# A change to a kernel

A Trainium2 kernel in raw Bass. Each change is traced through the code before it is run; then its result is given, and at the end why.

## The inputs

From the reference program:

~~~python
D_MODEL = 1024
BATCH = 1
SEQ = 512
DEPTH = 1
DEC_BATCH = 8
DEC_SEQ = 8
PAST_LEN = 4096
PAGE_SIZE = 128
N_BRANCH = 4
BR_WIDTH = D_MODEL // 2
SGU_GROUPS = 4
SGU_CHUNK = 128
SGU_GDIM = BR_WIDTH // SGU_GROUPS
LRU_HEADS = 4
LRU_HDIM = BR_WIDTH // LRU_HEADS
CONV_W = 4
LRU_C = 8.0
POOL_WINDOWS = (2, 4, 8, 16)
POOL_GROUPS = len(POOL_WINDOWS)
POOL_GDIM = BR_WIDTH // POOL_GROUPS
POOL_BUF = max(POOL_WINDOWS) - 1
HG_HEADS = 4
HG_DK = BR_WIDTH // HG_HEADS
HG_DV = BR_WIDTH // HG_HEADS
HG_CHUNK = 64
N_MEM = 256
X_HEADS = 4
X_HDIM = D_MODEL // X_HEADS
N_EXPERTS = 16
N_GROUPS = 4
EXPERTS_PER_GROUP = N_EXPERTS // N_GROUPS
TOP_K = 2
D_EXPERT = D_MODEL // 2
DN_ALPHA = (2 * DEPTH) ** 0.25
DN_BETA = (8 * DEPTH) ** -0.25
LN_EPS = 1e-5
RMS_EPS = 1e-6
SPLIT_POINTS = tuple(BR_WIDTH * k for k in range(1, 10))
IN_WIDTH = 9 * BR_WIDTH + N_BRANCH * D_MODEL
kernel_name = 'hybrid_gated_sgu_rglru_pool_hgrn2_moe_step'
~~~

The reference program's inputs, by name, type and shape:

~~~text
x_prompt: float32 [1, 512, 1024]
x_sample: float32 [8, 8, 1024]
mem_prompt: float32 [1, 256, 1024]
cache_mem_k: float32 [1, 8, 256, 4, 256]
cache_mem_v: float32 [1, 8, 256, 4, 256]
state_conv: float32 [1, 8, 3, 512]
state_rglru: float32 [1, 8, 512]
state_pool: float32 [1, 8, 15, 512]
state_hgrn: float32 [1, 8, 4, 128, 128]
ln_in_g: float32 [1024]
ln_in_b: float32 [1024]
w_in: float32 [1, 1024, 8704]
b_in: float32 [1, 8704]
sgu_ln_g: float32 [1, 512]
sgu_ln_b: float32 [1, 512]
sgu_w: float32 [1, 4, 128, 128]
sgu_b: float32 [1, 4, 128]
conv_w: float32 [1, 4, 512]
conv_b: float32 [1, 512]
lru_wr: float32 [1, 4, 128, 128]
lru_br: float32 [1, 512]
lru_wi: float32 [1, 4, 128, 128]
lru_bi: float32 [1, 512]
lru_lambda: float32 [1, 512]
pool_w: float32 [1, 4, 128, 128]
pool_b: float32 [1, 512]
pool_scale: float32 [1, 512]
hgrn_lb: float32 [1, 512]
hgrn_norm_g: float32 [1, 128]
w_branch: float32 [1, 4, 512, 1024]
w_out: float32 [1, 1024, 1024]
x_wq: float32 [1, 1024, 1024]
x_wk: float32 [1, 1024, 1024]
x_wv: float32 [1, 1024, 1024]
x_wo: float32 [1, 1024, 1024]
ln_g: float32 [1, 3, 1024]
ln_b: float32 [1, 3, 1024]
router_w: float32 [1024, 16]
router_b: float32 [16]
e_wg: float32 [1, 16, 1024, 512]
e_wu: float32 [1, 16, 1024, 512]
e_wd: float32 [1, 16, 512, 1024]
~~~

## The kernel

This version passes the check below. Parts that the changes do not touch are left out, as marked.

~~~python
from contextlib import ExitStack
import numpy as np
import concourse.bass as bass
from concourse import mybir
F32 = mybir.dt.float32
I32 = mybir.dt.int32
ALU = mybir.AluOpType
ACT = mybir.ActivationFunctionType
AX = mybir.AxisListType.X
D = 1024
W = 512
TP = 512
NSEQ, LSEQ = 8, 8
TS = NSEQ * LSEQ
T = TP + TS
P = 128
KD = D // P
KW = W // P
TILES = [P] * (TP // P) + [TS]
NT = len(TILES)
HALF = T // 2
PP = HALF * 2 - TP
PH = HALF - PP
# ... lines 24 to 72 left out
def psum_schedule():
    uses, count = {}, [0] * 8
    def add(name, bank):
        uses[name] = (bank, count[bank])
        count[bank] += 1
# ... lines 78 to 91 left out
    merge_base = None
    for step in mixer_steps():
        if step[0] == "merge":
            merge_base = merge_base or list(count)
# ... lines 96 to 135 left out
    return uses, merge_base, moe_base
# ... lines 137 to 139 left out
    return out
def mixer_steps():
    steps = [("z", "i", t, 0) for t in range(NT)]
    steps += [("z", g, h, n) for h in range(KW) for g in ("q", "f") for n in range(2)]
    rest = [("z", g, j, n) for g, j in z_units() for n in range(1 if g == "v" else 2)]
    own = [("hgrn", what, h) for h in range(KW) for what in ["prep", "keys", "state", "diag"]
           + [f"lev{n}" for n in range(len(LEVELS) + 2)] + ["out", "norm"]]
    while rest or own:
        if own:
            steps.append(own.pop(0))
        if rest:
            steps.append(rest.pop(0))
    units = [("merge", i, u) for i in range(PEEL) for u in range(16)]
    def merge(count):
        for _ in range(count):
# ... lines 155 to 173 stand in the diff
        steps.append(("sgu", "out", j))
    merge(len(units))
    steps.append(("states",))
    return steps
def step_units(step):
    if step[0] == "z":
        return [f"{step[1]}{step[2]}_{step[3]}"]
    if step[0] == "hgrn":
        what, h = step[1], step[2]
        if what == "keys":
            return [f"kdT{h}", f"kdS{h}"]
        if what == "state":
            return [f"U{h}", f"US{h}a", f"US{h}b"]
        if what == "diag":
            return [f"L{h}d", f"M{h}d"]
# ... lines 189 to 200 left out
    if step[1] != "product":
        return []
    return [f"{name}{step[2]}" for name in {"pool": ("pp", "ps"), "lru": ("rp", "ip", "rs"), "sgu": ("gp", "gs")}[step[0]]]
def weight_plan():
# ... lines 205 to 211 left out
    before = len(plan)
    plan += [(f"merge{i}_{k}", 1, f"mp{i}_{MERGE_LAST[k]}" if i < PEEL else None) for i in range(4) for k in range(6)]
# ... lines 214 to 217 left out
    for n, (name, dmas, last) in enumerate(plan):
        landed[n % RING] += 16 * dmas
        out.append((name, n % RING, landed[n % RING], last))
# ... lines 221 to 223 left out
def trunk(nc, x_p, x_s, mem, ck, cv, st_conv, st_h, st_pool, st_hg, ln_in_g, ln_in_b, w_in, b_in, sgu_g, sgu_b_ln,
# ... lines 225 to 227 left out
    uses, merge_base, moe_base = psum_schedule()
    steps = mixer_steps()
# ... lines 230 to 235 left out
    with ExitStack() as ctx:
        base = 16512
        def place(name, at, shape, dtype=F32):
            size = int(np.prod(shape[1:]))
            assert base + 4 * (at + size) <= 229344, name
            return nc.alloc_sbuf_tensor_at(name, shape, dtype, offset=base + 4 * at, align_bytes=4)
        def sem(name):
            return ctx.enter_context(nc.semaphore(name))
# ... lines 244 to 246 left out
        mer = place("mer", 26112, [P, KD, T])
        q_all = place("q_all", 26112, [P, KW, T])
        f_all = place("f_all", 28416, [P, KW, T])
        v_tok = place("v_tok", 30720, [P, NT, W])
        i_tok = place("i_tok", 33280, [P, NT, W])
        lng = place("lng", 35840, [P, D])
        lnb = place("lnb", 36864, [P, D])
        s_old = place("s_old", 35840, [P, NSEQ, P])
        s_new = place("s_new", 36864, [P, NSEQ, P])
        cst = place("cst", 37888, [P, C_N])
        pc = place("pc", 40520, [P, 120])
        wr = place("wr", 40640, [P, KW, P])
        wi = place("wi", 41152, [P, KW, P])
        wp = place("wp", 41664, [P, KW, P])
        swT = place("swT", 42176, [P, KW, P])
        sbT = place("sbT", 42688, [P, KW, TS])
        x_tok = place("x_tok", 42944, [P, NT, D])
        tmp = place("tmp", 42944, [P, 6, T])
# ... lines 265 to 270 stand in the diff
        bias_v = place("bias_v", 51628, [P, W])
        vm = place("vm", 52140, [P, 4, P])
        pst = place("pst", 52652, [P, KW, NSEQ * POOL_BUF])
        h0 = place("h0", 53132, [P, KW, NSEQ])
        mem_tok = place("mem_tok", 16896, [P, 2, D])
        memT = place("memT", 18944, [P, KD, NMEM])
        par = place("par", 20992, [P, P])
        raw_pool = place("raw_pool", 21120, [P, W])
        raw_conv = place("raw_conv", 21632, [P, W])
        raw_h = place("raw_h", 22144, [P, W])
        raw_sw = place("raw_sw", 22656, [P, KW, P])
        raw_sb = place("raw_sb", 23168, [P, KW, TS])
        k_stage = place("k_stage", 30720, [P, 2, D])
        v_stage = place("v_stage", 32768, [P, 2, D])
        small = place("small", 53164, [P, 44])
        st_out = place("st_out", 30720, [P, 3, W])
# ... lines 287 to 291 left out
        gate = place("gate", 33280, [P, 2, HALF])
        prod = place("prod", 33856, [P, 2, HALF])
# ... lines 294 to 328 left out
        bank = [ctx.enter_context(nc.psum_tensor(f"bank{b}", [P, 512], F32)) for b in range(8)]
        full = [sem(f"bank{b}_full") for b in range(8)]
        free = [sem(f"bank{b}_free") for b in range(8)]
        passed = sem("loop_wait_passed")
        landed = [sem(f"ring{k}_landed") for k in range(RING)]
        def acquire(eng, name):
            b, n = uses[name]
            if n:
                eng.wait_ge(free[b], n)
            return bank[b], full[b]
# ... lines 339 to 341 left out
        def plain_wait(eng, semaphore, value):
# ... lines 343 to 351 left out
        def arrived(eng, name):
            b, n = uses[name]
            eng.wait_ge(full[b], n + 1)
            return bank[b], free[b]
# ... lines 356 to 365 left out
        hg_vm, hg_sub, hg_exp, hg_x, hg_att, hg_rs, hg_done = (
# ... lines 367 to 373 left out
        v_normed, st_cols, sgu_done = sem("spatial_values_normed"), sem("state_columns"), sem("sgu_done")
        mer_add = sem("merge_added")
# ... lines 376 to 400 left out
        def _(sp):
            sp.dma_start(mem_tok[:], mem[0].rearrange("(m p) n -> p m n", p=P)).then_inc(mem_landed, 16)
            def slot_free(n):
                if n >= RING:
                    last = chunks[n - RING][3]
                    if last is None:
# ... lines 407 to 409 left out
                        sp.wait_ge(full[b], merge_base[b] + 8 * i + u // 2 + 1)
# ... lines 411 to 457 left out
            with sp.Fori(PEEL + 1, 4) as i:
                for k in range(6):
                    u = MERGE_LAST[k]
                    b = 2 + u % 2
                    loop_wait(sp, full[b], i * 8 + (merge_base[b] - 8 + u // 2 + 1))
# ... lines 463 to 498 left out
        def _(act):
            seen = [0]
            def link(ins):
                seen[0] += 1
                ins.then_inc(act_step, 1)
                act.wait_ge(act_step, seen[0])
# ... lines 505 to 534 left out
            def z_out(step):
                _, g, j, half = step
# ... lines 537 to 547 left out
                at = half * HALF
                if g == "xb":
                    if half == 0:
                        act.activation(xpad[:, j, 3:3 + HALF], ps[:, 0:HALF], fn, bias=b).then_inc(fr, 1)
                    else:
                        act.activation(xpad[:, j, 3 + HALF:3 + TP], ps[:, 0:PH], fn, bias=b)
                        dst = xpad[:, j, 3 + TP:].rearrange("p (b t) -> p b t", b=NSEQ)[:, :, 3:]
                        act.activation(dst, ps[:, PH:HALF].rearrange("p (b t) -> p b t", b=NSEQ), fn, bias=b).then_inc(fr, 1)
# ... lines 556 to 558 left out
                act.activation(dst[:, at:at + HALF], ps[:, 0:HALF], fn, bias=b).then_inc(fr, 1)
            def hgrn(what, h):
                if what == "prep":
                    if h:
                        act.wait_ge(hg_done, h)
# ... lines 564 to 566 left out
                    for half in range(2):
                        released(act, f"f{h}_{half}")
                    act.activation(tmp[:, 3], f, ACT.Sigmoid, scale=-1.0)
                    link(act.activation(tmp[:, 1], f, ACT.Abs))
                    link(act.activation(tmp[:, 1], tmp[:, 1], ACT.Exp, scale=-1.0))
                    act.activation(tmp[:, 4], tmp[:, 1], ACT.Ln, bias=small[:, 33:34]).then_inc(hg_ln, 1)
                elif what == "keys":
                    act.wait_ge(hg_b, h + 1)
                    act.activation(tmp[:, 1], tmp[:, 0], ACT.Exp).then_inc(hg_e, 1)
                    act.wait_ge(hg_d, h + 1)
                    act.activation(tmp[:, 4], tmp[:, 4], ACT.Exp).then_inc(hg_k, 1)
                    copy_out(f"kdT{h}", kdT[:, 0:4, :], (0, 512))
                    copy_out(f"kdS{h}", kdT[0:TS, 4, :], (0, P), TS)
                elif what.startswith("lev") and int(what[3:]) < len(LEVELS):
# ... lines 581 to 583 left out
                    e = tmp[:, 1 if int(what[3:]) % 2 == 0 else 4, 0:size]
                    act.activation(e, e, ACT.Exp).then_inc(hg_exp, 1)
                elif what == "out":
                    for name, a, b in ((f"OP{h}", 0, TP), (f"OS{h}", TP, T)):
                        ps, fr = arrived(act, name)
                        act.activation(tmp[:, 1, a:b], ps[:, 0:b - a], ACT.Copy)
                        act.activation(tmp[:, 4, a:b], ps[:, 0:b - a], ACT.Square).then_inc(fr, 1)
                elif what == "norm":
                    for name, a, b in ((f"SP{h}", 0, TP), (f"SS{h}", TP, T)):
                        ps, fr = arrived(act, name)
                        act.activation(tmp[:, 4, a:b], ps[:, 0:b - a], ACT.Ln, bias=small[:, 32:33],
                                       scale=1.0 / P).then_inc(fr, 1)
                    released(act, f"SP{h}")
                    released(act, f"SS{h}")
                    act.activation(tmp[:, 4], tmp[:, 4], ACT.Exp, scale=-0.5).then_inc(hg_rs, 1)
            def released(eng, name):
                b, n = uses[name]
                eng.wait_ge(free[b], n + 1)
            def lru(what, j):
                if what == "scan":
                    act.wait_ge(lr_m, j + 1)
# ... lines 605 to 610 stand in the diff
                    act.wait_ge(lr_u, 1)
                    act.activation(small[:, 20:24], small[:, 8:12], ACT.Ln).then_inc(lr_l, 1)
                for name, row, dst in ((f"rp{j}", PAR_BR, 1), (f"ip{j}", PAR_BI, 2)):
                    ps, fr = arrived(act, name)
                    act.activation(tmp[:, dst, 0:TP], ps[:, :], ACT.Sigmoid, bias=pc[:, row + j:row + j + 1]).then_inc(fr, 1)
                ps, fr = arrived(act, f"rs{j}")
                act.activation(tmp[:, 1, TP:T], ps[:, 0:TS], ACT.Sigmoid, bias=pc[:, PAR_BR + j:PAR_BR + j + 1])
                act.activation(tmp[:, 2, TP:T], ps[:, TS:2 * TS], ACT.Sigmoid,
                               bias=pc[:, PAR_BI + j:PAR_BI + j + 1]).then_inc(fr, 1)
                for name in (f"rp{j}", f"ip{j}", f"rs{j}"):
                    released(act, name)
                act.wait_ge(lr_c0, 2)
                link(act.activation(tmp[:, 3], tmp[:, 1], ACT.Exp, scale=pc[:, 109 + j:110 + j]))
                act.activation(tmp[:, 1], tmp[:, 1], ACT.Tanh, scale=pc[:, 113 + j:114 + j]).then_inc(lr_a, 1)
            def merge_unit(wait, i, u):
                d = (u // 4) * 2 + (u % 4) // 2
                b = u % 2
                wait(act, full[b], i * 8 + (merge_base[b] + u // 2 + 1))
                wait(act, free[2 + b], i * 8 + (merge_base[2 + b] + u // 2))
                col = i * (-8) + (PAR_BIN + GZ * KW + 8 * 3 + d)
                act.activation(gate[:, b, :], bank[b][:, 0:HALF], ACT.Sigmoid,
                               bias=pc[:, bass.ds(col, 1)]).then_inc(free[b], 1)
            for step in steps:
                if step[0] == "z":
                    z_out(step)
                elif step[0] == "hgrn":
                    hgrn(step[1], step[2])
                elif step[0] == "lru":
                    lru(step[1], step[2])
                elif step[0] == "merge":
                    if step == ("merge", 0, 0):
                        act.wait_ge(hg_done, KW)
                    merge_unit(plain_wait, step[1], step[2])
                elif step == ("sgu", "norm", 0):
# ... lines 645 to 647 left out
                elif step[0] == "states":
                    for k, (name, rows) in enumerate((("oc", 36), ("op", 120), ("oq", 15))):
                        copy_out(name, st_out[0:rows, k, :], (0, 512), rows)
            with act.Fori(PEEL, 4) as i:
                for u in range(16):
                    merge_unit(loop_wait, i, u)
# ... lines 654 to 660 left out
            for c in range(4):
                for n in range(4):
                    copy_out(f"q{c}{n}", qT[:, 2 * c + n // 2, (n % 2) * HALF:(n % 2) * HALF + HALF], (0, HALF))
# ... lines 664 to 691 left out
            def turn_rows(n_expr, u):
                loop_wait(act, full[2], n_expr + (moe_base[2] + 1))
                act.activation(xgT[:, u, 0:4, :], bank[2][:, :].rearrange("p (a b) -> p a b", a=4), ACT.Copy).then_inc(free[2], 1)
            act.wait_ge(full[2], moe_base[2] + 1)
            act.activation(xgT[:, 0, 0:4, :], bank[2][:, :].rearrange("p (a b) -> p a b", a=4), ACT.Copy).then_inc(free[2], 1)
# ... lines 697 to 699 left out
            with act.Fori(0, MOE_T // 2) as i:
                for u in range(2):
                    with act.If(i * 2 + u < used):
                        n = i * 2 + u
                        loop_wait(act, full[0], i * 2 + (moe_base[0] + u + 1))
                        act.activation(hs[:, u, :], bank[0][:, :], ACT.Silu).then_inc(free[0], 1)
                        turn_rows(i * 2 + (u + 1), 1 - u)
                        loop_wait(act, full[4], i * 2 + (moe_base[4] + u + 1))
                        act.activation(hT[:, u], bank[4][:, :].rearrange("p (a b) -> p a b", a=4), ACT.Copy).then_inc(free[4], 1)
                        loop_wait(act, full[5], i * 2 + (moe_base[5] + u + 1))
                        loop_wait(act, ys_stored[u], i * 16 + 16)
                        act.activation(y_out[:, u, 0:512], bank[5][:, :], ACT.Copy).then_inc(free[5], 1)
                        loop_wait(act, free[5], i * 2 + (moe_base[5] + u + 1))
                        loop_wait(act, free[6], i * 2 + (moe_base[6] + u + 1))
# ... lines 714 to 719 left out
        def _(pe):
# ... lines 721 to 723 left out
            def released(name):
                b, n = uses[name]
                pe.wait_ge(free[b], n + 1)
# ... lines 727 to 788 left out
            def z_mm(step):
                _, g, j, half = step
# ... lines 791 to 804 left out
                for k in range(KD):
                    m = mm(ps[:, 0:HALF], slot_k8(slot)[:, k, at:at + P], xT[:, k, half * HALF:half * HALF + HALF],
                           k == 0, k == KD - 1)
                m.then_inc(fu, 1)
            def hgrn(what, h):
                hc = slice(P * h, P * h + P)
                if what == "keys":
                    pe.wait_ge(hg_kd, h + 1)
                    ps, fu = acquire(pe, f"kdT{h}")
                    for c in range(4):
                        m = pe.transpose(ps[:, P * c:P * c + P], tmp[:, 4, P * c:P * c + P], ident)
                    m.then_inc(fu, 1)
                    ps, fu = acquire(pe, f"kdS{h}")
                    pe.transpose(ps[0:TS, 0:P], tmp[:, 4, TP:T], ident).then_inc(fu, 1)
                elif what == "state":
# ... lines 820 to 832 left out
                elif what == "diag":
                    pe.wait_ge(hg_ln, h + 1)
                    for half in range(2):
                        released(f"q{h}_{half}")
                    level(f"L{h}d", f"M{h}d", tmp[:, 3], q_all[:, h])
                elif what.startswith("lev"):
                    n = int(what[3:]) - 1
                    if 0 <= n < len(LEVELS):
                        pe.wait_ge(hg_x, len(LEVELS) * h + n + 1)
                        x = tmp[:, 2 if n % 2 == 0 else 5]
                        level(f"L{h}{n}", f"M{h}{n}" if LEVELS[n] <= 4 else None, x, x)
                elif what == "out":
# ... lines 845 to 861 left out
                elif what == "norm":
# ... lines 863 to 866 left out
                    mm(ps[:, :], ones, tmp[:, 4, 0:TP], True, True).then_inc(fu, 1)
                    ps, fu = acquire(pe, f"SS{h}")
                    mm(ps[:, 0:TS], ones, tmp[:, 4, TP:T], True, True).then_inc(fu, 1)
# ... lines 870 to 882 left out
            def merge_unit(wait, i, u):
                d, half, gk, pk = (u // 4) * 2 + (u % 4) // 2, u % 2, (1, 2, 4, 5)[u // 4], (0, 3)[u // 8]
                for k in (gk, pk):
                    s = (first_merge + k) % RING
                    wait(pe, landed[s], i * 16 + (chunk[f"merge0_{k}"][1]))
                wait(pe, free[half], i * 8 + (merge_base[half] + u // 2))
                g_w = slot_k8((first_merge + gk) % RING)
                for k in range(KD):
                    m = mm(bank[half][:, 0:HALF], g_w[:, k, P * (d % 2):P * (d % 2) + P],
                           xT[:, k, half * HALF:half * HALF + HALF], k == 0, k == KD - 1)
                m.then_inc(full[half], 1)
                wait(pe, free[2 + half], i * 8 + (merge_base[2 + half] + u // 2))
                p_w = slot_k4((first_merge + pk) % RING)
                for k in range(KW):
                    rhs = ob[:, bass.ds(3 - i, 1), k, half * HALF:half * HALF + HALF].rearrange("p a n -> p (a n)")
                    m = mm(bank[2 + half][:, 0:HALF], p_w[:, k, P * (d % 4):P * (d % 4) + P], rhs, k == 0, k == KW - 1)
                m.then_inc(full[2 + half], 1)
            for step in steps:
                if step[0] == "z":
                    z_mm(step)
                elif step[0] == "hgrn":
                    hgrn(step[1], step[2])
                elif step[0] == "merge":
                    if step[2] == 0:
                        if step[1] == 0:
                            pe.wait_ge(hg_done, KW)
                        else:
                            for j in range(KW):
                                released(f"pp{j}")
                                released(f"ps{j}")
                    merge_unit(plain_wait, step[1], step[2])
                elif step[0] != "states" and step[1] != "product":
                    pass
                elif step[0] == "pool":
                    j = step[2]
                    pe.wait_ge(ld_small, 16 * SMALL_LOADS)
                    pe.wait_ge(pl_d, j + 1)
                    both(wp[:, j, :], ob[:, 2, j], (f"pp{j}", f"ps{j}"))
# ... lines 921 to 927 stand in the diff
                    mm(ps[:, :], wi[:, j, :], x[:, 0:TP], True, True).then_inc(fu, 1)
                    ps, fu = acquire(pe, f"rs{j}")
                    mm(ps[:, 0:TS], wr[:, j, :], x[:, TP:T], True, True)
                    mm(ps[:, TS:2 * TS], wi[:, j, :], x[:, TP:T], True, True).then_inc(fu, 1)
                elif step[0] == "sgu":
                    j = step[2]
                    pe.wait_ge(v_normed, NT + 2)
                    ps, fu = acquire(pe, f"gp{j}")
                    for c in range(4):
                        m = mm(ps[:, P * c:P * c + P], v_tok[:, c, P * j:P * j + P], swT[:, j, :], True, True)
                    m.then_inc(fu, 1)
                    ps, fu = acquire(pe, f"gs{j}")
                    mm(ps[:, 0:TS], v_tok[0:TS, 4, P * j:P * j + P], sbT[0:TS, j, :], True, True).then_inc(fu, 1)
                elif step[0] == "states":
                    pe.wait_ge(st_cols, KW * 2)
                    for name, src, rows in (("oc", lambda j: att_m[:, 36 * j:36 * j + 36], 36),
                                            ("op", lambda j: att[:, 135 * j + 15:135 * j + 135], 120),
                                            ("oq", lambda j: att[:, 135 * j:135 * j + 15], 15)):
                        ps, fu = acquire(pe, name)
                        for j in range(KW):
                            m = pe.transpose(ps[0:rows, P * j:P * j + P], src(j), ident)
                        m.then_inc(fu, 1)
            pe.wait_ge(sgu_done, KW)
            with pe.Fori(PEEL, 4) as i:
                for u in range(16):
                    merge_unit(loop_wait, i, u)
            def token_major(name, x, w, t):
                rows = TILES[t]
                for s in range(2):
                    ps, fu = acquire(pe, f"{name}{t}{'ab'[s]}")
                    for c in range(2):
                        slot = arrived_chunk(f"{w}{2 * s + c}")
                        for k in range(KD):
# ... lines 961 to 967 stand in the diff
                turn_tokens("yT", x_tok, t, ln_out, NT + t + 1)
            for t in range(NT):
                released(f"yT{t}a")
                released(f"yT{t}b")
            for c in range(4):
                slot = arrived_chunk(f"wq{c}")
                for n in range(4):
                    ps, fu = acquire(pe, f"q{c}{n}")
                    for k in range(KD):
                        m = mm(ps[:, 0:HALF], slot_k8(slot)[:, k, P * (n // 2):P * (n // 2) + P],
                               xT[:, k, (n % 2) * HALF:(n % 2) * HALF + HALF], k == 0, k == KD - 1)
                    m.then_inc(fu, 1)
            k_use, v_use = [0, 0], [0, 0]
            def turn_keys(item):
                if item == ITEMS or not attention_item(item)[3]:
# ... lines 983 to 1073 left out
            def turn_gathered(u):
                for s in range(2):
                    for e in range(4):
                        c = 4 * s + e
                        m = pe.transpose(bank[2 + s][:, P * e:P * e + P], xg[:, u, P * c:P * c + P], ident)
                    m.then_inc(full[2 + s], 1)
            pe.wait_ge(xg_landed[0], 16)
            pe.wait_ge(free[2], moe_base[2])
            pe.wait_ge(free[3], moe_base[3])
            turn_gathered(0)
            used = tiles_used(pe)
            with pe.Fori(0, MOE_T // 2) as i:
                for u in range(2):
                    with pe.If(i * 2 + u < used):
                        loop_wait(pe, free[2], i * 2 + (moe_base[2] + u + 1))
                        loop_wait(pe, free[3], i * 2 + (moe_base[3] + u + 1))
                        for g in range(2):
                            loop_wait(pe, free[g], i * 2 + (moe_base[g] + u))
                            for c in range(2):
# ... lines 1093 to 1095 left out
                                for k in range(KD):
                                    m = mm(bank[g][:, 256 * c:256 * c + 256], xgT[:, u, k, :], w[:, k, :], k == 0, k == KD - 1)
# ... lines 1098 to 1100 left out
                        loop_wait(pe, free[1], i * 2 + (moe_base[1] + u + 1))
                        loop_wait(pe, free[4], i * 2 + (moe_base[4] + u))
                        for e in range(4):
                            m = pe.transpose(bank[4][:, P * e:P * e + P], hs[:, u, P * e:P * e + P], ident)
                        m.then_inc(full[4], 1)
                        loop_wait(pe, free[4], i * 2 + (moe_base[4] + u + 1))
                        for s in range(2):
                            k6 = 6 * u + 4 + s
                            loop_wait(pe, free[5 + s], i * 2 + (moe_base[5 + s] + u))
                            loop_wait(pe, mlanded[k6], i * 16 + (moe_landed[k6] + 16))
                            w = mring[:, k6, :].rearrange("p (k n) -> p k n", k=KW)
                            for k in range(KW):
                                m = mm(bank[5 + s][:, :], hT[:, u, k, :], w[:, k, :], k == 0, k == KW - 1)
                            m.then_inc(full[5 + s], 1)
        @block.vector
        def _(dve):
            seen = [0]
            def link(ins):
                seen[0] += 1
                ins.then_inc(dve_step, 1)
                dve.wait_ge(dve_step, seen[0])
            def released(name):
                b, n = uses[name]
                dve.wait_ge(free[b], n + 1)
# ... lines 1125 to 1144 left out
            def norm_tiles(get, g, b, done, before=None):
                first = n_ln[0]
                for t in range(NT + 1):
# ... lines 1148 to 1151 left out
                    if t:
                        norm_apply(first + t - 1, get(t - 1), g, b, TILES[t - 1], done)
# ... lines 1154 to 1158 left out
            def hgrn(what, h):
                b, e1, x2, kk, e4, x5 = (tmp[:, n] for n in range(6))
# ... lines 1161 to 1168 left out
                elif what == "keys":
# ... lines 1170 to 1175 left out
                    for half in range(2):
                        released(f"q{h}_{half}")
# ... lines 1178 to 1182 left out
                elif what == "state":
# ... lines 1184 to 1210 left out
                elif what == "diag":
# ... lines 1212 to 1217 left out
                elif what.startswith("lev"):
# ... lines 1219 to 1244 left out
                    if n >= 2:
                        l = n - 2
                        parts = [(f"L{h}{l}", 0, TP, (4, P), P)]
                        if LEVELS[l] <= 4:
                            parts.append((f"M{h}{l}", TP, T, (1, TS), TS))
# ... lines 1250 to 1262 left out
                elif what == "norm":
                    dve.wait_ge(hg_rs, h + 1)
                    for half in range(2):
                        released(f"go{h}_{half}")
                    link(dve.scalar_tensor_tensor(e1, e1, pc[:, PAR_NG:PAR_NG + 1], e4, ALU.mult, ALU.mult))
                    o = ob[:, 3, h, :]
                    dve.tensor_tensor(o, o, e1, ALU.mult).then_inc(hg_done, 1)
            LP, LS = POOL_BUF + TP, POOL_BUF + LSEQ
            def pool(what, j):
# ... lines 1272 to 1278 left out
                if what != "window":
# ... lines 1280 to 1284 left out
                    lo = 2 * h - 1
                    dst = csum[:, n % 2, :]
                    link(dve.tensor_tensor(dst[:, lo:], src[:, lo:], src[:, lo - h:LP + NSEQ * LS - h], ALU.add))
                    src = dst
                def prompt(t):
                    return t[:, POOL_BUF:LP]
                def samples(t):
                    return t[:, LP:].rearrange("p (b t) -> p b t", b=NSEQ)[:, :, POOL_BUF:]
                w = 1.0 / WINDOWS[j]
                link(dve.scalar_tensor_tensor(o[:, 0:TP], prompt(src), w, prompt(c), ALU.mult, ALU.subtract))
                dve.scalar_tensor_tensor(o[:, TP:T].rearrange("p (b t) -> p b t", b=NSEQ), samples(src), w, samples(c),
                                         ALU.mult, ALU.subtract)
                link(dve.tensor_tensor(small[:, 0:16], src[:, POOL_BUF:POOL_BUF + 16],
                                       cst[:, C_RC + 16 * j:C_RC + 16 * j + 16], ALU.mult))
                link(dve.tensor_tensor(o[:, 0:16], small[:, 0:16], c[:, POOL_BUF:POOL_BUF + 16], ALU.subtract))
                dve.tensor_copy(att[:, 135 * j:135 * j + 15], c[:, LP - 15:LP]).then_inc(st_cols, 1)
# ... lines 1301 to 1307 stand in the diff
                    dve.tensor_tensor(small[:, 0:4], small[:, 28:32], lam, ALU.max).then_inc(lr_c0, 1)
                    dve.wait_ge(lr_y, 1)
                    dve.tensor_scalar(small[:, 8:12], small[:, 4:8], 1.0, None, ALU.add).then_inc(lr_u, 1)
                    dve.wait_ge(lr_u, 1)
                    link(dve.tensor_scalar(small[:, 12:16], small[:, 8:12], -1.0, None, ALU.add))
                    link(dve.tensor_scalar(small[:, 16:20], small[:, 12:16], 0.0, None, ALU.is_equal))
                    link(dve.tensor_tensor(small[:, 12:16], small[:, 12:16], small[:, 16:20], ALU.add))
                    link(dve.reciprocal(small[:, 12:16], small[:, 12:16]))
                    dve.wait_ge(lr_l, 1)
                    link(dve.tensor_tensor(small[:, 20:24], small[:, 20:24], small[:, 16:20], ALU.add))
                    link(dve.tensor_tensor(small[:, 20:24], small[:, 20:24], small[:, 4:8], ALU.mult))
                    link(dve.tensor_tensor(small[:, 20:24], small[:, 20:24], small[:, 12:16], ALU.mult))
                    link(dve.scalar_tensor_tensor(small[:, 20:24], small[:, 28:32], 0.0, small[:, 20:24], ALU.max, ALU.add))
                    dve.tensor_scalar(pc[:, 109:113], small[:, 20:24], -LRU_C, None, ALU.mult)
                    dve.tensor_scalar(pc[:, 113:117], small[:, 20:24], LRU_C, None, ALU.mult).then_inc(lr_c0, 1)
                xs = xpad[:, j, 3 + TP:].rearrange("p (b t) -> p b t", b=NSEQ)
                for half in range(2):
                    released(f"xb{j}_{half}")
                released("cst")
                dve.wait_ge(zeroed, 4)
                dve.wait_ge(pl_d, KW)
                xo = x[:, TP:T].rearrange("p (b t) -> p b t", b=NSEQ)
                def cw(k):
                    return pc[:, PAR_CW + KW * k + j:PAR_CW + KW * k + j + 1]
                cb = pc[:, PAR_CB + j:PAR_CB + j + 1]
                dve.tensor_scalar(x[:, 0:TP], xpad[:, j, 0:TP], cw(0), cb, ALU.mult, ALU.add)
                link(dve.tensor_scalar(xo, xs[:, :, 0:LSEQ], cw(0), cb, ALU.mult, ALU.add))
                for k in range(1, CONV_W):
                    dve.scalar_tensor_tensor(x[:, 0:TP], xpad[:, j, k:k + TP], cw(k), x[:, 0:TP], ALU.mult, ALU.add)
                    ins = dve.scalar_tensor_tensor(xo, xs[:, :, k:k + LSEQ], cw(k), xo, ALU.mult, ALU.add)
                    if k < CONV_W - 1:
                        link(ins)
                ins.then_inc(lr_xc, 1)
                dve.tensor_copy(att_m[:, 36 * j:36 * j + 3], xpad[:, j, TP:TP + 3])
# ... lines 1342 to 1356 stand in the diff
                dve.tensor_tensor(g[:, TP:T:LSEQ], g[:, TP:T:LSEQ], small[:, 0:8], ALU.add)
                link(dve.tensor_tensor(a, a, cst[:, C_RL:C_RL + T], ALU.mult))
                link(dve.tensor_tensor_scan(hh, a, g, 0.0, ALU.mult, ALU.add))
                dve.tensor_copy(att_m[:, 36 * j + 27:36 * j + 28], hh[:, TP - 1:TP])
                dve.tensor_copy(att_m[:, 36 * j + 28:36 * j + 36], hh[:, TP + LSEQ - 1:T:LSEQ]).then_inc(st_cols, 1)
                for half in range(2):
                    released(f"yg{j}_{half}")
                o = ob[:, 1, j]
                link(dve.tensor_tensor(o, o, hh, ALU.mult))
            def sgu(what, j):
                if what == "norm":
                    dve.wait_ge(biased, 2 * NT)
                    dve.wait_ge(ld_rows, 32 + 48)
                    norm_tiles(lambda t: v_tok[0:TILES[t], t, :], sg_g, sg_b, v_normed)
                    released("sgw")
                    released("wbd")
                    dve.tensor_tensor(swT[:], swT[:], cview(C_TRI, P, (KW, P)), ALU.mult).then_inc(v_normed, 1)
                    dve.tensor_tensor(sbT[0:TS], sbT[0:TS], cview(C_TRI, TS, (KW, TS)), ALU.mult).then_inc(v_normed, 1)
                if what != "out":
                    return
                t0 = tmp[:, 0]
                row = sgu_rows[:, P * j:P * j + P]
                ps, fr = arrived(dve, f"gp{j}")
                dve.tensor_tensor(t0[:, 0:TP].rearrange("p (a c) -> p a c", c=P),
                                  ps[:, :].rearrange("p (a c) -> p a c", c=P),
                                  row.unsqueeze(1).to_broadcast([P, 4, P]), ALU.add).then_inc(fr, 1)
                ps, fr = arrived(dve, f"gs{j}")
                dve.tensor_tensor(t0[:, TP:T].rearrange("p (a c) -> p a c", c=LSEQ),
                                  ps[:, 0:TS].rearrange("p (a c) -> p a c", c=LSEQ),
                                  row[:, 0:LSEQ].unsqueeze(1).to_broadcast([P, NSEQ, LSEQ]), ALU.add).then_inc(fr, 1)
                released(f"gp{j}")
                released(f"gs{j}")
                for half in range(2):
# ... lines 1390 to 1404 stand in the diff
                    hgrn(step[1], step[2])
# ... lines 1406 to 1412 stand in the diff
                    sgu(step[1], step[2])
            with dve.Fori(PEEL, 4) as i:
                for u in range(16):
                    merge_unit(loop_wait, i, u)
            def freed(name, ins):
                b, n = uses[name]
                ins.then_inc(free[b], 1)
                dve.wait_ge(free[b], n + 1)
            def residual(name, t):
                rows = TILES[t]
                for s in range(2):
                    ps, _ = arrived(dve, f"{name}{t}{'ab'[s]}")
                    x = x_tok[0:rows, t, 512 * s:512 * s + 512]
                    freed(f"{name}{t}{'ab'[s]}", dve.scalar_tensor_tensor(x, x, ALPHA, ps[0:rows, :], ALU.mult, ALU.add))
            def tile_of(t):
                return x_tok[0:TILES[t], t, :]
            dve.wait_ge(ld_x, 32 * NT)
# ... lines 1430 to 1467 left out
            names = ("score", "select", "first", "second", "scratch", "chosen", "weight", "combine", "slot", "equal")
# ... lines 1469 to 1482 left out
            sel, fst, snd = by(arr["select"], 4), by(arr["first"], 4), by(arr["second"], 4)
# ... lines 1484 to 1486 left out
            link(dve.scalar_tensor_tensor(arr["scratch"], arr["first"], -1e30, arr["select"], ALU.mult, ALU.add))
# ... lines 1488 to 1492 left out
            link(dve.tensor_tensor(arr["chosen"], arr["first"], arr["second"], ALU.add))
# ... lines 1494 to 1556 left out
            dve.tensor_copy(xgT[:, 0, 4:8, :], bank[3][:, :].rearrange("p (a b) -> p a b", a=4)).then_inc(free[3], 1)
            used = tiles_used(dve)
            with dve.Fori(0, MOE_T // 2) as i:
                for u in range(2):
                    with dve.If(i * 2 + u < used):
                        loop_wait(dve, full[1], i * 2 + (moe_base[1] + u + 1))
                        loop_wait(dve, free[0], i * 2 + (moe_base[0] + u + 1))
                        dve.tensor_tensor(hs[:, u, :], hs[:, u, :], bank[1][:, :], ALU.mult).then_inc(free[1], 1)
                        loop_wait(dve, full[3], i * 2 + (moe_base[3] + u + 2))
                        dve.tensor_copy(xgT[:, 1 - u, 4:8, :], bank[3][:, :].rearrange("p (a b) -> p a b", a=4)).then_inc(free[3], 1)
                        loop_wait(dve, full[6], i * 2 + (moe_base[6] + u + 1))
                        loop_wait(dve, ys_stored[u], i * 16 + 16)
                        dve.tensor_copy(y_out[:, u, 512:1024], bank[6][:, :]).then_inc(free[6], 1)
# ... lines 1570 to 1583 left out
        def _(pool):
# ... lines 1585 to 1620 left out
            for (st, out, k) in ((k_stage, o_mk, 3), (v_stage, o_mv, 7)):
                for c in range(k - 3, k + 1):
                    b, n = uses[f"kv{c}"]
                    pool.wait_ge(free[b], n + 1)
                pool.dma_start(out[0, 0].rearrange("(m p) h d -> p m (h d)", p=P), st[:]).then_inc(kv_stored, 16)
            def released(name):
                b, n = uses[name]
                pool.wait_ge(free[b], n + 1)
            def add_bias(buf, rows, name):
                pool.wait_ge(ld_bias, 32)
                for t in range(NT):
                    released(f"{name}{t}_0")
                    v = buf[0:TILES[t], t, :]
                    pool.tensor_tensor(v, v, rows[0:TILES[t]], ALU.add).then_inc(biased, 1)
            add_bias(i_tok, bias_i, "i")
            for h in range(KW):
                if h:
                    b, n = uses[f"OS{h - 1}"]
                    pool.wait_ge(full[b], n + 1)
                else:
                    pool.wait_ge(ln_out, NT)
                pool.dma_start(s_old[:], st_hg[0, :, h].rearrange("b k v -> k b v")).then_inc(s0_landed, 16)
                released(f"U{h}")
                pool.dma_start(o_hg_p[0, 0, h], s_pr[:, 3, :]).then_inc(hg_stored, 16)
                released(f"US{h}a")
# ... lines 1646 to 1652 stand in the diff
                    pool.memset(cpad[:, j, 0:POOL_BUF], 0.0)
                else:
                    pool.wait_ge(pl_d, j - 1)
                for half in range(2):
                    released(f"c{j}_{half}")
                released("pst")
                c = cpad[:, j % 2]
                cs = c[:, LP:].rearrange("p (b t) -> p b t", b=NSEQ)
                pool.tensor_copy(c[:, POOL_BUF:LP], ob[:, 2, j, 0:TP])
                pool.tensor_copy(cs[:, :, 0:POOL_BUF], pst[:, j, :].rearrange("p (b t) -> p b t", b=NSEQ))
                pool.tensor_copy(cs[:, :, POOL_BUF:], ob[:, 2, j, TP:T].rearrange("p (b t) -> p b t", b=NSEQ)).then_inc(pl_pad, 1)
            add_bias(v_tok, bias_v, "v")
            pool.wait_ge(hg_stored, 32 * KW)
            pool.wait_ge(biased, 2 * NT)
            load_rows(sg_g[:], sgu_g[0])
            load_rows(sg_b[:], sgu_b_ln[0])
# ... lines 1669 to 1671 left out
            for name in ("oc", "op", "oq"):
                released(name)
            outs = ((o_conv_p[0, 0], st_out[0:3, 0, :]), (o_conv_s[0].rearrange("b t c -> (b t) c"), st_out[3:27, 0, :]),
                    (o_h_p[0], st_out[27:28, 0, :]), (o_h_s[0], st_out[28:36, 0, :]),
                    (o_pool_s[0].rearrange("b t c -> (b t) c"), st_out[0:120, 1, :]), (o_pool_p[0, 0], st_out[0:15, 2, :]))
            for dst, src in outs:
                pool.dma_start(dst, src).then_inc(out_stored, 16)
            pool.wait_ge(sgu_done, KW)
            pool.wait_ge(v_normed, NT + 2)
            for t in range(NT):
                pool.dma_start(x_tok[0:TILES[t], t, :], x0_d[P * t:P * t + TILES[t], :]).then_inc(ld_x, 16)
            load_rows(lng[:], ln_g[0, 0])
            load_rows(lnb[:], ln_b[0, 0])
            pool.wait_ge(ld_x, 32 * NT)
            spare = MOE_T - MOE_MIN
            pool.dma_start(ys_d[MOE_MIN * P:].rearrange("(t p) n -> p t n", p=P),
# ... lines 1688 to 1694 stand in the diff
                item = loads[n]
                kset = attention_item(item)[2]
                if n >= 2:
                    before = loads[n - 2] if n > 2 else 3
                    b, use = uses[f"O{before}b" if values else f"KT{loads[n - 2]}_3"]
                    pool.wait_ge(full[b], use + 1)
                prompt, samples = ((o_mk, ck), (o_mv, cv))[values]
                src = prompt[0, 0] if item == 0 else samples[0, item - 4]
                dst, landed_kv = ((kv_k, k_landed), (kv_v, v_landed))[values]
                pool.dma_start(dst[kset][:], src.rearrange("(m p) h d -> p m (h d)", p=P)).then_inc(landed_kv[kset], 16)
            load_memory(0, 0)
            for n in range(len(loads)):
                if n + 1 < len(loads):
                    load_memory(n + 1, 0)
                load_memory(n, 1)
                if n == 1:
# ... lines 1711 to 1762 left out
def kernel(**inputs):
# ... lines 1764 to 1771 left out
    for name, a in named:
        arrays[f"in_{name}_dram"] = a
        args.append(nc.dram_tensor(f"in_{name}_dram", a.shape, _mybir.dt.from_np(a.dtype), kind="ExternalInput").ap())
    for i, shape in enumerate(_OUTS):
        args.append(nc.dram_tensor(f"out_{i}_dram", shape, _mybir.dt.float32, kind="ExternalOutput").ap())
# ... lines 1777 to 1779 left out
~~~

## The check

Each version is built for the chip and then run in the instruction-level simulator with its race detector on. The run must end, and the outputs must be finite and agree with the reference within bounds. A version can fail by a data race, a semaphore race, a deadlock, NaN or inf, wrong values, a read of memory that it has not written, or a refusal by the build. The simulator fills memory that was never written with NaN and refuses most reads of bytes that still belong to an earlier tile. The race detector takes semaphore waits and drains, with what follows from them, as order. Queue order serves between TensorE's matmuls and transposes, except in the row-tile case below; on another engine it does not order a compute instruction's write after an earlier compute instruction's read, whatever the distance. It also counts as data races, when nothing orders them, two engines on one PSUM bank and 32-partition quadrant, reads included; two matmuls from different row tiles of one tiling mode into one bank and quadrant; and two Pool instructions in which different Q7 cores both read or both write the same 16 partitions, the cores being counted from each operand's start partition. A wait on an engine's compute instruction covers its earlier compute instructions. Most reads of SBUF or PSUM bytes last written under another tensor's name are refused, padding included.

## Change 1, to the kernel above

~~~diff
--- before.py
+++ after.py
@@ -155,19 +155,27 @@
             if units:
                 steps.append(units.pop(0))
     for j in range(KW):
-        steps += [("pool", "window", j), ("pool", "product", j)]
+        steps.append(("pool", "window", j))
+        merge(1)
+        steps.append(("pool", "product", j))
         merge(1)
         steps.append(("pool", "out", j))
+    steps.append(("lru", "conv", 0))
+    merge(1)
+    steps.append(("lru", "product", 0))
+    for j in range(KW):
         merge(1)
-    for j in range(KW):
-        steps += [("lru", "conv", j), ("lru", "product", j)]
-        merge(2)
         steps.append(("lru", "gate", j))
-        merge(2)
+        merge(1)
+        if j < KW - 1:
+            steps.append(("lru", "conv", j + 1))
+            merge(1)
+            steps.append(("lru", "product", j + 1))
+            merge(1)
         steps.append(("lru", "scan", j))
         merge(1)
     steps.append(("sgu", "norm", 0))
-    merge(1)
+    merge(2)
     for j in range(KW):
         steps.append(("sgu", "product", j))
         merge(1)
@@ -265,6 +273,7 @@
         att = place("att", 46400, [P, T])
         att_m = place("att_m", 46976, [P, T])
         kdT = place("kdT", 47552, [P, 5, P])
+        conv_out = [tmp[:, 0], place("conv_odd", 47552, [P, T])[:]]
         s_pr = place("s_pr", 48192, [P, 4, P])
         xpad = place("xpad", 48704, [P, KW, 3 + TP + NSEQ * (3 + LSEQ)])
         bias_i = place("bias_i", 51116, [P, W])
@@ -605,6 +614,8 @@
                     act.activation(tmp[:, 1], tmp[:, 1], ACT.Sqrt).then_inc(lr_s, 1)
                 if what != "product":
                     return
+                if j:
+                    act.wait_ge(st_cols, KW + j)
                 if j == 0:
                     act.wait_ge(lr_c0, 1)
                     act.activation(small[:, 4:8], small[:, 0:4], ACT.Exp, scale=-1.0).then_inc(lr_y, 1)
@@ -921,7 +932,7 @@
                 elif step[0] == "lru":
                     j = step[2]
                     pe.wait_ge(lr_xc, j + 1)
-                    x = tmp[:, 0]
+                    x = conv_out[j % 2]
                     ps, fu = acquire(pe, f"rp{j}")
                     mm(ps[:, :], wr[:, j, :], x[:, 0:TP], True, True).then_inc(fu, 1)
                     ps, fu = acquire(pe, f"ip{j}")
@@ -961,7 +972,7 @@
                             m = mm(ps[0:rows, 256 * c:256 * c + 256], x[:, k, P * t:P * t + rows], slot_k8(slot)[:, k, :],
                                    k == 0, k == KD - 1)
                     m.then_inc(fu, 1)
-            pe.wait_ge(mer_add, 1 + 4 * 16)
+            pe.wait_ge(mer_add, 3 * 16)
             for t in range(NT):
                 token_major("mix", mer, "wo", t)
             for t in range(NT):
@@ -1301,7 +1312,7 @@
                 dve.tensor_copy(att[:, 135 * j + 15:135 * j + 135].rearrange("p (b t) -> p b t", b=NSEQ),
                                 c[:, LP:].rearrange("p (b t) -> p b t", b=NSEQ)[:, :, LSEQ:]).then_inc(pl_d, 1)
             def lru_conv(j):
-                x = tmp[:, 0]
+                x = conv_out[j % 2]
                 if j == 0:
                     lam = pc[:, PAR_LAM:PAR_LAM + 4]
                     link(dve.tensor_scalar(small[:, 28:32], lam, -1.0, None, ALU.mult))
@@ -1342,15 +1353,15 @@
                 dve.tensor_copy(att_m[:, 36 * j + 3:36 * j + 27].rearrange("p (b t) -> p b t", b=NSEQ),
                                 xs[:, :, LSEQ:LSEQ + 3])
             def lru_gate(j):
-                x, r, g, a, u, hh = (tmp[:, n] for n in range(6))
+                r, g, a, u, hh = (tmp[:, n] for n in range(1, 6))
                 dve.wait_ge(lr_xc, j + 1)
                 dve.wait_ge(lr_a, j + 1)
-                link(dve.tensor_tensor(g, g, x, ALU.mult))
+                link(dve.tensor_tensor(g, g, conv_out[j % 2], ALU.mult))
                 link(dve.tensor_scalar(u, r, 1.0, None, ALU.add))
                 link(dve.reciprocal(u, u))
                 dve.scalar_tensor_tensor(r, r, 2.0, u, ALU.mult, ALU.mult).then_inc(lr_m, 1)
             def lru_scan(j):
-                x, r, g, a, u, hh = (tmp[:, n] for n in range(6))
+                r, g, a, u, hh = (tmp[:, n] for n in range(1, 6))
                 dve.wait_ge(lr_s, j + 1)
                 link(dve.tensor_tensor(g, g, r, ALU.mult))
                 link(dve.tensor_tensor(small[:, 0:8], a[:, TP:T:LSEQ], h0[:, j, :], ALU.mult))
@@ -1390,15 +1401,20 @@
                     released(f"u{j}_{half}")
                 dve.tensor_tensor(ob[:, 0, j], ob[:, 0, j], t0, ALU.mult).then_inc(sgu_done, 1)
                 dve.wait_ge(sgu_done, j + 1)
-            def merge_unit(wait, i, u):
+            def merge_unit(wait, i, u, first=False, second=False):
                 d, half = (u // 4) * 2 + (u % 4) // 2, u % 2
                 nb = 2 + half
                 wait(dve, full[nb], i * 8 + (merge_base[nb] + u // 2 + 1))
                 wait(dve, free[half], i * 8 + (merge_base[half] + u // 2 + 1))
-                wait(dve, mer_add, i * 16 + (u + 1))
+                o = mer[:, d, half * HALF:half * HALF + HALF]
+                if first:
+                    dve.tensor_tensor(o, gate[:, half, :], bank[nb][:, 0:HALF], ALU.mult).then_inc(free[nb], 1)
+                    wait(dve, free[nb], i * 8 + (merge_base[nb] + u // 2 + 1))
+                    return
+                if not (second and u == 0):
+                    wait(dve, mer_add, (i - 1) * 16 + u)
                 dve.tensor_tensor(prod[:, half, :], gate[:, half, :], bank[nb][:, 0:HALF], ALU.mult).then_inc(free[nb], 1)
                 wait(dve, free[nb], i * 8 + (merge_base[nb] + u // 2 + 1))
-                o = mer[:, d, half * HALF:half * HALF + HALF]
                 dve.tensor_tensor(o, o, prod[:, half, :], ALU.add).then_inc(mer_add, 1)
             for step in steps:
                 if step[0] == "hgrn":
@@ -1406,7 +1422,9 @@
                 elif step[0] == "pool":
                     pool(step[1], step[2])
                 elif step[0] == "merge":
-                    merge_unit(plain_wait, step[1], step[2])
+                    if step == ("merge", 0, 0):
+                        dve.wait_ge(hg_done, KW)
+                    merge_unit(plain_wait, step[1], step[2], step[1] == 0, step[1] == 1)
                 elif step[0] == "lru" and step[1] != "product":
                     {"conv": lru_conv, "gate": lru_gate, "scan": lru_scan}[step[1]](step[2])
                 elif step[0] == "sgu":
@@ -1646,7 +1664,6 @@
                 released(f"US{h}b")
                 pool.dma_start(o_hg_s[0, :, h].rearrange("b k v -> k b v"), s_new[:]).then_inc(hg_stored, 16)
             pool.wait_ge(hg_done, KW)
-            pool.memset(mer[:], 0.0).then_inc(mer_add, 1)
             LP, LS = POOL_BUF + TP, POOL_BUF + LSEQ
             for j in range(KW):
                 if j < 2:
@@ -1688,7 +1705,7 @@
                            x_tok[:, 0:1, :].to_broadcast([P, spare, D])).then_inc(rows_filled, 16)
             pool.dma_start(rw[:], rt_w.rearrange("(k p) e -> p k e", p=P)).then_inc(rt_landed, 16)
             pool.wait_ge(kv_stored, 32)
-            pool.wait_ge(mer_add, 1 + 4 * 16)
+            pool.wait_ge(mer_add, 3 * 16)
             pool.wait_ge(out_stored, 16 * 7)
             loads = [0] + list(range(4, ITEMS))
             def load_memory(n, values):
~~~

### Trace

1. Hunks in order.
- `mixer_steps`: merges are respaced, and ("lru","conv",j+1) and ("lru","product",j+1) now stand between ("lru","gate",j) and ("lru","scan",j).
- New tensor `conv_odd` at word 47552, [P, T], over `kdT`; `conv_out = [tmp[:, 0], conv_odd]`.
- ACT `lru` product: new `act.wait_ge(st_cols, KW + j)` for j > 0.
- PE `lru` product reads `conv_out[j % 2]`.
- PE waits `mer_add` at 48 instead of 65.
- DVE `lru_conv` and `lru_gate` use `conv_out[j % 2]`; `lru_scan` drops `x`.
- DVE `merge_unit`: branch 0 writes `mer` directly, with no `mer_add` increment; the `mer_add` wait becomes `(i - 1) * 16 + u`.
- DVE waits `hg_done` >= KW before ("merge",0,0).
- Pool `memset(mer)` and its `mer_add` increment are removed.
- Pool waits `mer_add` at 48.

2. Merge count. Old: 8 (pool) + 20 (lru) + 1 + 4 (sgu) = 33 requests. New: 8 + 1 + (5·3 + 3) + 2 + 4 = 33. PEEL's value is left out; PE's `merge_unit` step handling has a case for i = 0 and one for i > 0 gated on the pool products, which fits PEEL = 2, 32 units. Pool consumes units (0,0)..(0,7). Then conv0, (0,8), product0, (0,9), gate0, (0,10), conv1, (0,11), product1, (0,12), scan0, (0,13), (0,14), gate1, (0,15), conv2, (1,0). Unit (1,0) follows all `pp`/`ps` releases. `merge` tolerates an empty list through `if units`.

3. `conv_odd` extent: 47552 + 576 = 48128, below `s_pr` at 48192, inside `kdT` (640 words). Is the first write, conv1 on DVE, ordered after the `kdT` readers? The PE "state" matmuls that read it are in left-out lines; they precede "out" and "norm" on PE, whose results feed ACT's `hg_rs`, then DVE's `hg_done`. DVE's new `dve.wait_ge(hg_done, KW)` covers that chain. conv1 writes `x[:, 0:TP]` and `xo` (TP:T), all 576 columns, before PE reads them after `pe.wait_ge(lr_xc, 2)`. No later `kdT` read is printed.

4. Conv buffer reuse. conv2 writes `tmp[:, 0]`, last read by gate0 (`link(dve.tensor_tensor(g, g, conv_out[0]...))`, linked) and by PE product0 (gate0 waited `lr_a` >= 1, which follows ACT's release of `rp0`, `ip0`, `rs0`). conv3 writes `conv_odd` after gate1 in the same way. `sgu` out writes `tmp[:, 0]` after gate3. These reuses are ordered.

5. ACT product(j+1) overwrites `tmp[:, 1]`, `tmp[:, 2]`, `tmp[:, 3]`, which scan(j) on DVE reads as r, g, a. The new wait is meant to hold it. Printed increments of `st_cols`: one per pool window (4), one per `lru_scan` (`dve.tensor_copy(att_m[...28:...36], hh...).then_inc(st_cols, 1)`), total 8, which agrees with `pe.wait_ge(st_cols, KW * 2)`. So `KW + j` = 5 for j = 1 is reached only by scan0's copy. As data ordering the value is right: that copy follows the linked scan instruction that reads a and g.

6. Can scan0 on DVE reach that increment? `lru_scan` opens with `dve.wait_ge(lr_s, j + 1)`. The printed increment of `lr_s` is ACT's `act.activation(tmp[:, 1], tmp[:, 1], ACT.Sqrt).then_inc(lr_s, 1)` inside `lru`, after `act.wait_ge(lr_m, j + 1)` under `if what == "scan":`. The hunk starting at 605 shows the Sqrt line first, at the indent of the scan branch. So `lr_s` rises only at ACT's ("lru","scan",j) step.

7. Order on ACT. ACT walks `for step in steps` and calls `lru(step[1], step[2])` in list order. For j = 0 the list is gate0, merge, conv1, merge, product1, merge, scan0. For "gate" and "conv" ACT emits nothing (`if what != "product": return`). ACT therefore emits: product0, merges (0,9), (0,10), (0,11), then product1, whose first line is `act.wait_ge(st_cols, 5)`, then merge (0,12), then scan0's wait and Sqrt. The Trainium skill, "PSUM — Partial Sum Buffer", states that the ScalarE queue is strict FIFO, so the Sqrt cannot pass the blocked wait.

8. State at that point. `st_cols` = 4 from the pool windows. DVE runs gate0 (`lr_m` = 1), merge (0,10), conv1 (`lr_xc` = 2), merge (0,11), then merge (0,12), which waits `free[0]` for ACT's gate sigmoid of unit (0,12). That sigmoid sits on ACT behind the `st_cols` wait. Beyond it, scan0 needs `lr_s` >= 1, also behind the wait. `lru_conv` carries no `st_cols` increment: its last printed copies to `att_m` have no `then_inc`. The pool function's last copy increments `pl_d`. The cycle is: ACT waits `st_cols` >= 5; the fifth increment is in DVE scan0; DVE scan0 waits on ACT instructions queued after that wait. It holds on every schedule, and PE stalls next on `free` of the merge banks.

9. Does any fault come before the hang? The new direct write of `mer` by branch 0 covers words 26112..30720, `q_all` and `f_all`. Their readers end before `hg_done` = 4, which DVE now waits on. The write reads `gate` after `free[half]` and bank `nb` after `full[nb]`; one PSUM input, legal on VectorE. ACT's next `gate[:, b]` write waits `free[2 + b]`, incremented by this same instruction. The 16 units give d = 0..7 and both halves, so all of `mer` would be written under its own name.

10. The removed memset took no wait with it; `pool.wait_ge(hg_done, KW)` remains. The added merge between pool window and product: bank assignment in `psum_schedule` is partly left out and follows `mixer_steps`; merges use banks 0..3 with `merge_base` taken at the first merge. PE product j waits `pl_d` >= j+1, which DVE posts in window j before merge; no cycle forms there.

11. `mer_add` counts, not reached. Branches 1..3 give 48 increments, matching both new waits. Unit (1,u) waits u, (2,0) waits 16, (3,15) waits 47, each the count of earlier increments. Unit (1,0) reads `mer` written in branch 0, closed by the `free[nb]` wait after each direct write. In the loop `(i - 1) * 16 + u` is a register expression; `loop_wait` is left out, so its handling cannot be checked here.

12. Weighing. Steps 3, 4, 9 and 11 close the new accesses and counts. Steps 6 to 8 give a certain cycle at ("lru","product",1): ACT blocks on `st_cols` >= 5 ahead of the Sqrt that DVE's scan0 needs before it can post that increment. Nothing printed races before it. The forecast is a deadlock.

Verdict before the run: it deadlocks (chance of passing: 2 in 100).

### Result

The version deadlocked.

~~~text
DeadlockException: Deadlock detected!
simulate(): machine quiescent with 41 timeline(s) still parked — deadlock:
  core 0 I-220: parked on SemWait { wait: SyncWait { sync_type: semaphore, id: 103, ant_name: Some("bank3_full"), wait_mode: sem_ge_imm, wait_value: Some(26), wait_reg: None }, receive_overhead_ns: 0 }
  core 0 I-3334: parked on SemWait { wait: SyncWait { sync_type: semaphore, id: 108, ant_name: Some("bank0_free"), wait_mode: sem_ge_imm, wait_value: Some(26), wait_reg: None }, receive_overhead_ns: 29 }
  core 0 I-6692: parked on SemWait { wait: SyncWait { sync_type: semaphore, id: 108, ant_name: Some("bank0_free"), wait_mode: sem_ge_imm, wait_value: Some(26), wait_reg: None }, receive_overhead_ns: 7 }
[cut]
~~~

## Trying a fix

Steps 6 to 8 found it. Both `bank0_free` waits for 26 fit unit (0,12) on DVE and (0,14) on PE with a base of 19, starved by ACT's blocked `st_cols` wait, which the cut message does not show. `scan` must precede the next `product`.

~~~diff
--- before.py
+++ after.py
@@ -171,8 +171,9 @@
             steps.append(("lru", "conv", j + 1))
             merge(1)
+        steps.append(("lru", "scan", j))
+        merge(1)
+        if j < KW - 1:
             steps.append(("lru", "product", j + 1))
             merge(1)
-        steps.append(("lru", "scan", j))
-        merge(1)
     steps.append(("sgu", "norm", 0))
     merge(2)
~~~

ACT now issues the Sqrt of scan j before product j+1 waits for `st_cols`, so DVE can post the awaited increment. `conv` j+1 still runs ahead of `scan` j in its own buffer, and the 33 merge requests stay. `psum_schedule` follows the same list. The remaining risk is a fault hidden by the hang, in the left-out readers of `kdT` or in `loop_wait` with `(i - 1) * 16 + u`. Chance of passing: 85 in 100.

The patched version passed the check.

The run confirms that the new step order ends the deadlock, on the simulator only, since the patched version was not run on a chip. It cures the fault: the `st_cols` wait stays. PE now takes product j+1 one merge unit later. The base of 19 is inferred from the two waits; the bank uses that give it are left out.

## Why change 1 failed

A wait can be met only if nothing that its increment depends on stands behind it on the waiting engine's in-order queue. The rule comes from the code here: the `st_cols` increment depends on ACT's own later instructions. Before the change, scan j preceded conv j+1 on DVE, so `lr_xc`, through PE's products, ordered ACT's overwrite of `tmp`. A chip would hang too (not run): the Trainium skill, "Debugging Trainium Hangs", names unsatisfiable semaphore waits as a cause.

The trace in hindsight. Steps 5 to 8 decided it, and they hold. The counts 33, 33, 48 and the extents 48128 and 30720 recompute. Step 2 inferred PEEL = 2 from how the merge steps are handled, not from a printed value; step 3 rested on left-out `kdT` readers, step 10 on left-out bank assignment, step 11 on `loop_wait`. The patched version keeps `conv_odd`, the direct `mer` write and the `mer_add` counts, so the doubts of steps 3, 10 and 11 are settled for the simulator; the value of PEEL stays inferred. The runs showed no second fault.

To carry over. When a wait is added or work around a wait is reordered, find the exact increment that meets the wait and check that nothing it depends on is emitted after the wait on the waiting engine's own queue.
